# A change to a kernel

A Trainium2 kernel in Tile for eight cores. Each change is traced through the code before it is run; then its result is given, and at the end why.

## The inputs

From the reference program:

~~~python
D_MODEL = 1024
BATCH = 1
SEQ = 512
DEPTH = 2
CHUNK = 64
Q_BLOCK = 128
HEAD_DIM = 64
SB_HEADS = 8
SW_Q_HEADS = 8
SW_KV_HEADS = 2
SW_WINDOW = 128
SW_WINDOW_CHUNKS = SW_WINDOW // CHUNK
SB_W = SB_HEADS * HEAD_DIM
SW_Q_W = SW_Q_HEADS * HEAD_DIM
SW_KV_W = SW_KV_HEADS * HEAD_DIM
AB_IN = 3 * SB_W + SW_Q_W + 2 * SW_KV_W
AB_MIX = SB_W + SW_Q_W
HG_DK = 128
HG_HEADS = D_MODEL // HG_DK
HG_DV = D_MODEL // HG_HEADS
HG_KEY = HG_HEADS * HG_DK
HG_VAL = HG_HEADS * HG_DV
HG_IN = 2 * HG_KEY + 2 * HG_VAL
D_FF = 2816
CONV_W = 3
EPS = 1e-6
N_EVEN = (DEPTH + 1) // 2
N_ODD = DEPTH // 2
kernel_name = "chunk_causal_stickbreak_swa_hgrn2_hybrid"
_drawn_inputs = setup_float32
def setup_float32(seed: int = 0) -> dict:
    key = jax.random.key(0)
    ks = jax.random.split(key, 24)
    f32 = jnp.float32
    def nrm(k, shape, scale):
        return jax.random.normal(k, shape, f32) * scale
    return {
        "x": nrm(ks[0], (BATCH, SEQ, D_MODEL), 1.0),
        "c": nrm(ks[1], (BATCH, D_MODEL), 1.0),
        "ada_w": nrm(ks[2], (DEPTH, D_MODEL, 6 * D_MODEL), 0.5 * D_MODEL ** -0.5),
        "ada_b": nrm(ks[3], (DEPTH, 6 * D_MODEL), 0.01),
        "norm_mix_g": 1.0 + nrm(ks[4], (DEPTH, D_MODEL), 0.02),
        "norm_ffn_g": 1.0 + nrm(ks[5], (DEPTH, D_MODEL), 0.02),
        "ab_w_in": nrm(ks[6], (N_EVEN, D_MODEL, AB_IN), D_MODEL ** -0.5),
        "ab_sinks": nrm(ks[7], (N_EVEN, SW_Q_HEADS), 0.5),
        "ab_w_out": nrm(ks[8], (N_EVEN, AB_MIX, D_MODEL), AB_MIX ** -0.5),
        "hg_w_in": nrm(ks[9], (N_ODD, D_MODEL, HG_IN), D_MODEL ** -0.5),
        "hg_lb_gamma": nrm(ks[10], (DEPTH, HG_KEY), 1.0),
        "hg_onorm_g": 1.0 + nrm(ks[11], (N_ODD, HG_DV), 0.02),
        "hg_w_out": nrm(ks[12], (N_ODD, HG_VAL, D_MODEL), HG_VAL ** -0.5),
        "ffn_w_gate": nrm(ks[13], (DEPTH, D_MODEL, D_FF), D_MODEL ** -0.5),
        "ffn_w_up": nrm(ks[14], (DEPTH, D_MODEL, D_FF), D_MODEL ** -0.5),
        "ffn_conv_w": nrm(ks[15], (DEPTH, CONV_W, D_FF), CONV_W ** -0.5),
        "ffn_conv_b": nrm(ks[16], (DEPTH, D_FF), 0.01),
        "ffn_w_down": nrm(ks[17], (DEPTH, D_FF, D_MODEL), D_FF ** -0.5),
        "final_g": 1.0 + nrm(ks[18], (D_MODEL,), 0.02),
    }
def setup_float32(seed=0):
    import zlib
    import numpy as np
    out = dict(_drawn_inputs(seed))
    spreads = {}
    factors = {'ada_b': 3.217,
     'norm_mix_g': 6.092,
     'norm_ffn_g': 6.072,
     'ab_sinks': 8.0,
     'hg_onorm_g': 23.357,
     'ffn_conv_b': 8.0,
     'final_g': 8.262}
    for name, (base, spread) in spreads.items():
        noise = np.random.default_rng([zlib.crc32(name.encode()), seed]).standard_normal(out[name].shape)
        drawn = base * np.exp(spread * noise) if base else spread * noise
        out[name] = __import__('jax').numpy.asarray(drawn.astype(out[name].dtype))
    for name, factor in factors.items():
        out[name] = (out[name] * factor).astype(out[name].dtype)
    return out
def setup_inputs():
    return {k: jnp.asarray(v).astype(jnp.bfloat16) for k, v in setup_float32(0).items()}
~~~

## The kernel

This version passes the check below. Parts that the changes do not touch are left out, as marked.

~~~python
from contextlib import ExitStack
import numpy as np
import ml_dtypes
import concourse.bass as bass
from concourse import mybir
ALU = mybir.AluOpType
AF = mybir.ActivationFunctionType
AX = mybir.AxisListType
BF = mybir.dt.bfloat16
HF = mybir.dt.float16
F32 = mybir.dt.float32
I32 = mybir.dt.int32
A8 = ("core_a", "core_b", "hbm")
GROUP = [list(range(8))]
EPS = 1e-6
NEG = -1e30
CT = ((0, 128), (128, 128), (256, 96))
def input_shard_spec():
    return {
        "c": (None, A8),
        "ada_w": (None, A8, None),
        "ab_sinks": (None, A8),
# ... lines 23 to 34 left out
    ident = np.eye(128)
# ... lines 36 to 56 left out
def kernel(tc, ins, outs):
    nc = tc.nc
    out = outs[0]
    V, S, P, G, SP = nc.vector, nc.scalar, nc.tensor, nc.gpsimd, nc.sync
# ... lines 61 to 66 left out
    with ExitStack() as es:
# ... lines 68 to 70 left out
        def T(name, shape, dt=HF, bufs=1, tag=None):
            return pool.tile(shape, dt, name=name, tag=tag or name, bufs=bufs)
        def MM(shape, dt=F32):
            return mm.tile(shape, dt, name="mmt", tag="mm")
        def AT(shape, dt=F32):
            return at.tile(shape, dt, name="att", tag="at")
        def gather(dst, src, stream, pat="R p f -> S p R f"):
            with tc.collective(replica_groups=GROUP, shared_outs=[dst], sems=1, stream=stream) as cc:
                (recv,) = cc.sems
                inc = cc.remote_dma_broadcast_einops(dst, src, remote_sem=recv, repeat=pat)
                cc.wait_inc(recv, inc, acquire=[dst])
        def alltoall(dst, src, stream):
            with tc.collective(replica_groups=GROUP, shared_outs=[dst], sems=1, stream=stream) as cc:
                (recv,) = cc.sems
                inc = cc.remote_dma_broadcast_einops(dst, src, remote_sem=recv, rearrange="R p S f -> S p R f")
                cc.wait_inc(recv, inc, acquire=[dst])
        SYNC = mybir.DependencyInfo(mybir.DependencyClass.Sync, mybir.DependencyReason.DATA)
        ET = mybir.EngineType
        es.enter_context(tc.manual_schedule(engines={ET.PE, ET.DVE, ET.Activation}))
        ACT = S.activation
        pin = S.preload_act_table_set
        def warm(n):
            ps = MM([128, 512])
            for _ in range(n):
                P.matmul(ps[:], lhsT=ident, rhs=cb[:, 0:512], start=True, stop=True)
        def run(*gens):
            for g in gens:
                next(g, None)
# ... lines 99 to 102 left out
        ada = {}
        def load_ada(l, c0, cn, D=SP.dma_start):
            t = T(f"ada{l}_{c0}", [128, cn], BF, tag=f"ada{cn}")
            for u in range(0, cn, 2048):
                D(out=t[:, u:u + 2048], in_=ins["ada_w"][l, :, c0 + u:c0 + u + 2048])
            for j in range(cn // 128):
                ada[l, c0 // 128 + j] = t[:, 128 * j:128 * j + 128]
# ... lines 110 to 112 left out
        id16 = T("id16", [128, 128])
        S.dma_start(out=id16[:], in_=id_d[:, :])
        sm1 = T("sm1", [128, 128], BF)
        S.dma_start(out=sm1[0:96, :], in_=ins["ada_b"].rearrange("l (r c) -> (l r) c", c=128))
        S.dma_start(out=sm1[96:112, :], in_=ins["norm_mix_g"].rearrange("l (r c) -> (l r) c", c=128))
        S.dma_start(out=sm1[112:128, :], in_=ins["norm_ffn_g"].rearrange("l (r c) -> (l r) c", c=128))
        cb = T("cb", [128, 768], BF)
        S.dma_start(out=cb[:], in_=cb_d[:, :])
# ... lines 121 to 129 left out
        wg = [T(f"wg{l}", [128, 8, 704], BF) for l in range(2)]
        wd = [T("wd0", [128, 3, 1024], BF), None]
# ... lines 132 to 134 left out
        def load_gu(l, D):
            D(out=wg[l][:, :, 0:352], in_=ins["ffn_w_gate"][l].rearrange("(k p) n -> p k n", p=128))
            D(out=wg[l][:, :, 352:704], in_=ins["ffn_w_up"][l].rearrange("(k p) n -> p k n", p=128))
        def load_down(l, D):
            if l:
                wd[1] = T("wd1", [128, 3, 1024], BF, tag="w6k")
            D(out=wd[l][:, 0:2, :], in_=ins["ffn_w_down"][l, 0:256, :].rearrange("(k p) n -> p k n", p=128))
            D(out=wd[l][0:96, 2, :], in_=ins["ffn_w_down"][l, 256:352, :])
        chain = []
        def late_loads(after):
            def D(**kw):
                i = SP.dma_start(**kw)
                tc.add_manual_dep(i.ins, after.ins.name, SYNC)
                chain.append(i)
            def DG(**kw):
                i = G.dma_start(**kw)
                tc.add_manual_dep(i.ins, after.ins.name, SYNC)
# ... lines 152 to 167 left out
        def C(**kw):
            i = SP.dma_start(**kw)
            tc.add_manual_dep(i.ins, chain[-1].ins.name, SYNC)
            chain.append(i)
        w_hg = ins["hg_w_in"][0].rearrange("(k p) n -> p k n", p=128)
        def load_hg(D, js):
            for j in js:
                j0 = (1, 0, 2, 3)[j]
                D(out=whg[:, :, 128 * j:128 * j + 128], in_=w_hg[:, :, bass.ds(1024 * j0 + pid * 128, 128)])
        ident, neg_tri, neg_one, strict, m16 = (cb[:, 128 * j:128 * j + 128] for j in range(5))
        m16x2 = cb[:, 512:768].rearrange("p (b t) -> p b t", b=2)
        ones_f = T("ones_f", [128, 128], F32)
        V.memset(ones_f[:], 1.0)
        ones_b = T("ones_b", [128, 1], BF)
        V.memset(ones_b[:], 1.0)
        eps_t = T("eps_t", [128, 1], F32)
        V.memset(eps_t[:], EPS)
        LEV = (64, 32, 16, 8)
        qz = [T(f"qz{h}", [128, 4, 256]) for h in range(2)]
        kz = [T(f"kz{h}", [128, 4, 256]) for h in range(2)]
        qds = [T(f"qd{h}", [128, 2, 256], BF) for h in range(2)]
# ... lines 189 to 192 left out
        V.tensor_scalar(ctmp[:, 0:1], ccol[:], -40.0, None, op0=ALU.max)
        ACT(ctmp[:, 1:2], ctmp[:, 0:1], AF.Exp, scale=-1.0)
        ACT(ctmp[:, 2:3], ctmp[:, 1:2], AF.Ln, bias=1.0)
        ACT(ctmp[:, 3:4], ctmp[:, 2:3], AF.Exp, scale=-1.0)
        cond = T("cond", [128, 1])
        V.tensor_tensor(cond[:], ccol[:], ctmp[:, 3:4], op=ALU.mult)
        modv = T("modv", [128, 96], F32)
        def ada_part(l, j0, j1):
            n = j1 - j0
            ps = AT([128, 48])
            for j in range(j0, j1):
                P.matmul(ps[:, j - j0:j - j0 + 1], lhsT=ada[l, j], rhs=cond[:], start=True, stop=True)
            snd = T(f"adas{l}{j0}", [128, n], F32)
            V.tensor_copy(snd[:], ps[:, 0:n])
            rcv = T(f"adar{l}{j0}", [128, 8, n], F32)
            gather(rcv[:], snd[:], "mod")
            yield
            V.tensor_reduce(modv[:, 48 * l + j0:48 * l + j1], rcv[:].rearrange("p r n -> p n r"), AX.X, ALU.add)
            V.tensor_tensor(modv[:, 48 * l + j0:48 * l + j1], modv[:, 48 * l + j0:48 * l + j1], smT[:, 48 * l + j0:48 * l + j1], op=ALU.add)
        def mod(l, v):
            return modv[:, 48 * l + 8 * v:48 * l + 8 * v + 8]
        def norm_cols(l, which):
            v0 = 3 * which
            a = T(f"na{l}{which}", [128, 8], F32)
            V.scalar_tensor_tensor(a[:], mod(l, v0 + 1), 1.0, smT[:, 96 + 16 * which + 8 * l:104 + 16 * which + 8 * l], op0=ALU.add, op1=ALU.mult)
            sh = T(f"nsh{l}{which}", [128, 8])
            V.tensor_copy(sh[:], mod(l, v0))
            return a, sh
        def gate_col(l, which):
            tmp = T(f"gtmp{l}{which}", [128, 8], F32)
            g = T(f"gcol{l}{which}", [128, 1], F32)
            V.tensor_tensor(tmp[:], mod(l, 2 + 3 * which), onehot[:], op=ALU.mult)
            V.tensor_reduce(g[:], tmp[:], AX.X, ALU.add)
            return g
        def scale_w(engs, w, a, n, ks=range(8)):
            i = None
            for k in ks:
                if engs[k % len(engs)] is V:
                    i = V.tensor_scalar(w[:, k, 0:n].bitcast(HF), w[:, k, 0:n], a[:, k:k + 1], None, op0=ALU.mult)
                else:
                    S.activation(w[:, k, 0:n].bitcast(HF), w[:, k, 0:n], AF.Copy, scale=a[:, k:k + 1])
            return i
        def bias_cols(name, w, sh, ranges):
            ps = AT([128, 8])
            b = T(name, [128, 8], F32)
            for m, (c0, cn) in enumerate(ranges):
                for k in range(8):
                    P.matmul(ps[0:cn, m:m + 1], lhsT=w[:, k, c0:c0 + cn], rhs=sh[:, k:k + 1], start=k == 0, stop=k == 7)
            m = 0
            while m < len(ranges):
                e = m
                while e < len(ranges) and ranges[e][1] == ranges[m][1]:
                    e += 1
                V.tensor_copy(b[0:ranges[m][1], m:e], ps[0:ranges[m][1], m:e])
                m = e
            return b
        def bias_rows(name, w, sh, n):
            c = bias_cols(name + "_c", w, sh, [(128 * j, 128) for j in range(n)])
            hl = T(name + "_h", [128, 2, n], BF)
            V.tensor_copy(hl[:, 0, :], c[:, 0:n])
            V.tensor_tensor(hl[:, 1, :], c[:, 0:n], hl[:, 0, :], op=ALU.subtract)
            def rows():
                ps = AT([128, 128 * n])
                for j in range(n):
                    for part in range(2):
                        P.matmul(ps[:, 128 * j:128 * j + 128], lhsT=hl[:, part, j:j + 1].broadcast_to([128, 128]), rhs=ident, start=part == 0, stop=part == 1)
                b = T(name, [128, 128 * n], F32)
                V.tensor_copy(b[:], ps[:])
                return b
            return rows
        smp = AT([128, 128], BF)
        P.transpose(smp[:], sm1[:], ident)
        smT = T("smT", [128, 128], F32)
        V.tensor_copy(smT[:], smp[:])
        ad = ada_part(0, 0, 16)
        run(ad)
        ss0 = T("ss0", [64, 2], F32)
        junk = T("junk", [64, 1024], BF, tag="rep")
        ACT(junk[:], xt[:], AF.Square, accum_out=ss0[:, 0:1])
        ACT(ss0[:, 1:2], ss0[:, 0:1], AF.Ln, scale=1.0 / 1024, bias=eps_t[0:64])
        ACT(ss0[:, 1:2], ss0[:, 1:2], AF.Exp, scale=-0.5)
        xn = xt[:].bitcast(HF)
        V.tensor_scalar(xn, xt[:], ss0[:, 1:2], None, op0=ALU.mult)
        xps = MM([128, 8, 64], HF)
        for k in range(8):
            P.transpose(xps[:, k, :], xn[:, 128 * k:128 * k + 128], id16[0:64, 0:64])
# ... lines 279 to 316 left out
        def attn0(h):
# ... lines 318 to 399 left out
            for bb in range(2):
                n = 2 * h + bb
                us = (1,) if n == 0 else (0, 1)
                for u in us:
                    P.matmul(po[64:128, 128 * bb:128 * bb + 128], lhsT=vv[:, n - 1 + u, 64:128], rhs=ptbs[bb][:, u, :], start=u == us[0], stop=u == 1, skip_group_check=True)
            for bb in range(2):
                js = [j for j in plan if j <= 2 * h + bb][::-1]
                for j in js:
                    t, c, q, w = plan[j]
                    cc0 = c + 128 * bb - q
                    P.matmul(po[0:64, 128 * bb:128 * bb + 128], lhsT=vv[:, j, 0:64], rhs=wts[t][:, cc0:cc0 + 128], start=j == js[0], stop=j == js[-1], skip_group_check=True)
            mark_i[f"attn{h}"] = V.tensor_copy(o0[h][:], po[:])
            gather(og[h][:], o0[h][:], h)
            yield
        mark_i = {}
        xg = {}
        def sumsq(sq, dst, c0):
            p1 = AT([128, 2])
            for b in range(2):
                P.matmul(p1[:, b:b + 1], lhsT=sq[:, 128 * b:128 * b + 128], rhs=ones_b[:], start=True, stop=True)
            hi = dst[:, c0:c0 + 2].bitcast(BF)
            V.tensor_copy(hi, p1[:])
            V.tensor_tensor(dst[:, c0 + 2:c0 + 4].bitcast(BF), p1[:], hi, op=ALU.subtract)
        def residual(key, h, ps, gcol):
            xb = T("xb", [128, 260], HF, bufs=2)
            V.scalar_tensor_tensor(xb[:, 0:256], ps, gcol[:], xres[h][:], op0=ALU.mult, op1=ALU.add)
            sq = T("sq", [128, 256], BF, bufs=2)
            V.tensor_tensor(sq[:], xb[:, 0:256], xb[:, 0:256], op=ALU.mult)
            yield
            sumsq(sq, xb, 256)
            xg[key, h] = T("xg", [128, 8, 260], HF, bufs=4)
            gather(xg[key, h][:], xb[:], h)
            mark_i[key, h] = V.scalar_tensor_tensor(xres[h][:], ps, gcol[:], xres[h][:], op0=ALU.mult, op1=ALU.add)
        half_t = T("half_t", [128, 2], F32)
        V.memset(half_t[:], -0.5)
        ident_f = T("ident_f", [128, 128], F32)
        V.tensor_copy(ident_f[:], ident)
        def rstd_cols(xg, c0):
            ms = T("ms", [128, 2], F32, bufs=2)
            V.tensor_reduce(ms[:], xg[:, :, c0:c0 + 4].bitcast(BF).rearrange("p r (l b) -> p b r l", l=2), AX.XY, ALU.add)
            V.tensor_scalar(ms[:], ms[:], 1.0 / 1024, EPS, op0=ALU.mult, op1=ALU.add)
            r = T("rst", [128, 2], F32, bufs=4)
            G.tensor_tensor(r[:], ms[:], half_t[:], op=ALU.pow)
            return r
        def rstd_bcast(r):
            ps = AT([128, 2, 128])
            for b in range(2):
                P.matmul(ps[:, b, :], lhsT=r[:, b:b + 1].broadcast_to([128, 128]), rhs=ident_f[:], start=True, stop=True)
            rb = T("rbc", [128, 256], F32, bufs=2)
            S.copy(rb[:], ps[:].rearrange("p b t -> p (b t)"))
            return rb
        def outproj(l, h, src, g, key):
            ps = MM([128, 256])
            for k in range(8):
                P.matmul(ps[:], lhsT=wout[l][:, k, :].bitcast(HF) if l else wout[l][:, k, :], rhs=src[h][:, k, :], start=k == 0, stop=k == 7)
            yield from residual(key, h, ps[:], g)
            yield
        def conv_prep(l):
            dg = T("convd", [128, 9, 128], BF, bufs=2)
            wsum = T("convs", [128, 3], F32, bufs=2)
            for t, (c0, cn) in enumerate(CT):
                for j in range(3):
                    S.activation(dg[:, 3 * t + j, :], ident, AF.Copy, scale=smT2[:, 6 * t + 3 * l + j:6 * t + 3 * l + j + 1])
                V.tensor_reduce(wsum[:, t:t + 1], smT2[:, 6 * t + 3 * l:6 * t + 3 * l + 3], AX.X, ALU.add)
            return dg, wsum
        def ffn_prep(l, conv, engs):
            dg, wsum = conv
            a, sh = norm_cols(l, 1)
            g = gate_col(l, 1)
            rng = [(c0, cn) for c0, cn in CT] + [(352 + c0, cn) for c0, cn in CT]
            b = bias_cols(f"bffn{l}", wg[l], sh, rng)
            if l == 0:
                scale_w(engs, wg[l], a, 704)
            cbias = T("convb", [128, 3], F32, bufs=2)
            nb = T("convn", [128, 3], F32, bufs=2)
            V.memset(cbias[:], 0.0)
            for t, (c0, cn) in enumerate(CT):
                V.scalar_tensor_tensor(cbias[0:cn, t:t + 1], wsum[0:cn, t:t + 1], b[0:cn, t:t + 1], smT2[0:cn, 18 + 2 * t + l:19 + 2 * t + l], op0=ALU.mult, op1=ALU.add)
                V.tensor_scalar(nb[0:cn, t:t + 1], b[0:cn, t:t + 1], -1.0, None, op0=ALU.mult)
            return (b, g, dg, cbias, nb), lambda *ks: scale_w(engs, wg[l], a, 704, ks)
        pads = {}
        def ffn(l, h, prep, key_in, key_out):
            b, g, dg, cbias, nb = prep
            x = xg[key_in, h]
            a = T("fa", [128, 3, 258], HF, bufs=2)
            ga = T("fg", [128, 3, 256], BF, bufs=2)
            act = T("fact", [128, 3, 256], BF, bufs=2)
            for t, (c0, cn) in enumerate(CT):
                src = nb[0:cn, t:t + 1].broadcast_to([cn, 2]) if h == 0 else pads[l][0:cn, t, 256:258]
                V.tensor_copy(a[0:cn, t, 0:2], src)
            pads[l] = a
            r = rstd_cols(x, 256)
            pg = []
            for t, (c0, cn) in enumerate(CT):
                ps = MM([128, 256])
                pg.append(ps)
                for k in range(8):
                    P.matmul(ps[0:cn, :], lhsT=wg[l][:, k, c0:c0 + cn].bitcast(HF), rhs=x[:, k, 0:256], start=k == 0, stop=k == 7)
                if t == 0:
                    yield
            yield
            rb = rstd_bcast(r)
            pu0 = MM([128, 256])
            for k in range(8):
                P.matmul(pu0[:], lhsT=wg[l][:, k, 352:480].bitcast(HF), rhs=x[:, k, 0:256], start=k == 0, stop=k == 7)
            for t, (c0, cn) in enumerate(CT):
                mark_i[f"fa{l}{h}"] = V.tensor_tensor(a[0:cn, t, 2:258], pg[t][0:cn, :], rb[0:cn, :], op=ALU.mult)
            yield
            for t, (c0, cn) in enumerate(CT):
                pu = MM([128, 256]) if t else pu0
                for k in range(8) if t else ():
                    P.matmul(pu[0:cn, :], lhsT=wg[l][:, k, 352 + c0:352 + c0 + cn].bitcast(HF), rhs=x[:, k, 0:256], start=k == 0, stop=k == 7)
                pc = AT([128, 256])
                for j in range(3):
                    P.matmul(pc[0:cn, :], lhsT=dg[0:cn, 3 * t + j, 0:cn], rhs=a[0:cn, t, j:j + 256], start=j == 0, stop=j == 2)
                ACT(ga[0:cn, t, :], pc[0:cn, :], AF.Gelu_apprx_tanh, bias=cbias[0:cn, t:t + 1])
                u = T("fu", [128, 256], BF, bufs=2)
                V.tensor_tensor(u[0:cn, :], pu[0:cn, :], rb[0:cn, :], op=ALU.mult)
                mark_i[f"ffn{l}{h}"] = V.scalar_tensor_tensor(act[0:cn, t, :], u[0:cn, :], b[0:cn, 3 + t:4 + t], ga[0:cn, t, :], op0=ALU.add, op1=ALU.mult)
                yield
            ys = T("fys", [128, 8, 256], BF, bufs=2)
            pd = [MM([128, 2, 256]) for _ in range(4)]
            for ts in ((0, 1), (2,)):
                for fp in range(4):
                    for ff in range(2):
                        f = 2 * fp + ff
                        for t in ts:
                            cn = CT[t][1]
                            P.matmul(pd[fp][:, ff, :], lhsT=wd[l][0:cn, t, 128 * f:128 * f + 128], rhs=act[0:cn, t, :], start=t == 0 and ff == 0, stop=t == 2, skip_group_check=True)
                    if 2 in ts:
                        (V.tensor_copy if fp % 2 else S.copy)(ys[:, 2 * fp:2 * fp + 2, :], pd[fp][:])
            yr = T("fyr", [128, 8, 256], BF, bufs=2)
            alltoall(yr[:], ys[:], h)
            yield
            ps = AT([128, 256])
            for r8 in range(8):
                P.matmul(ps[:], lhsT=ident, rhs=yr[:, r8, :], start=r8 == 0, stop=r8 == 7)
            if key_out == "x2":
                yield from residual("x2", h, ps[:], g)
                yield
                return
            fg = smT2[:, 26:27]
            xb = T("xb", [128, 260], HF, bufs=2)
            V.scalar_tensor_tensor(xb[:, 0:256], ps[:], g[:], xres[h][:], op0=ALU.mult, op1=ALU.add)
            xf = T("xfin", [128, 256], BF, bufs=2)
            ACT(xf[:], xb[:, 0:256], AF.Copy, scale=fg)
            xs = T("xsend", [128, 260], BF, bufs=2)
            sq = T("sq", [128, 256], BF, bufs=2)
            V.tensor_tensor(sq[:], xb[:, 0:256], xb[:, 0:256], op=ALU.mult)
            yield
            sumsq(sq, xs, 256)
            pt = AT([128, 2, 128], BF)
            for bb in range(2):
                P.transpose(pt[:, bb, :], xf[:, 128 * bb:128 * bb + 128], ident)
            S.copy(xs[:, 0:256].rearrange("p (b t) -> p b t", b=2), pt[:])
            fin = T("xfr", [128, 8, 260], BF, bufs=2, tag="fyr")
            gather(fin[:], xs[:], h)
            yield
            r = rstd_cols(fin, 256)
            fo = T("xfo", [128, 2, 8, 128], BF, bufs=2, tag="fys")
            fv = fin[:, :, 0:256].rearrange("p r (b f) -> p r b f", b=2)
            for bb in range(2):
                if bb or h:
                    V.tensor_scalar(fo[:, bb], fv[:, :, bb, :], r[:, bb:bb + 1], None, op0=ALU.mult)
                else:
                    ACT(fo[:, bb], fv[:, :, bb, :], AF.Copy, scale=r[:, bb:bb + 1])
                t0 = 256 * h + 128 * bb
                (SP if bb else S).dma_start(out=out[0, t0:t0 + 128, :], in_=fo[:, bb].rearrange("p r f -> p (r f)"))
            yield
        whg = T("whg", [128, 8, 512], BF, tag="w8k")
        pA, pB, aA, aB = proj0(0), proj0(1), attn0(0), attn0(1)
        run(pA, aA, pA, aA, pA)
        ad = ada_part(0, 16, 48)
        run(ad)
# ... lines 574 to 578 left out
        for h in range(2):
# ... lines 580 to 582 left out
            V.tensor_copy(xres[h][:], ps[:])
        run(aA, pB, aA, pB, pB)
        load_hg(C, range(4))
        C(out=wout[1][:], in_=ins["hg_w_out"][0].rearrange("(r p) n -> p r n", p=128))
        load_gu(1, C)
        load_down(1, C)
        run(aB, aB, aA, aA)
        run(aB)
        run(ad)
        g0 = gate_col(0, 0)
        run(aB)
        smp2 = AT([128, 128], BF)
        P.transpose(smp2[:], sm2[:], ident)
        smT2 = T("smT2", [128, 128], F32)
        V.tensor_copy(smT2[:], smp2[:])
        conv0 = conv_prep(0)
        oA, oB = outproj(0, 0, og, g0, "x1"), outproj(0, 1, og, g0, "x1")
        run(oA, aB, oA, aB)
        prep0, scale0 = ffn_prep(0, conv0, (V, S, V, V, S, V, V, S))
        lbt = T("lbt", [128, 4, 128], F32)
        V.tensor_tensor(lbt[:, 0, :], lbg[:, 1, :], lbg[:, 0, :], op=ALU.subtract)
        V.tensor_scalar(lbt[:, 0, :], lbt[:, 0, :], -40.0, None, op0=ALU.max)
        ACT(lbt[:, 1, :], lbt[:, 0, :], AF.Exp, scale=-1.0)
        ACT(lbt[:, 1, :], lbt[:, 1, :], AF.Ln, bias=1.0)
        ACT(lbt[:, 2, :], lbt[:, 1, :], AF.Exp, scale=-1.0)
        V.tensor_scalar(lbt[:, 3, :], lbt[:, 2, :], -1.0, 1.0, op0=ALU.mult, op1=ALU.add)
        lbrow = lbt[:, 2:3, :].broadcast_to([128, 2, 128])
        olbrow = lbt[:, 3:4, :].broadcast_to([128, 2, 128])
        pin("gelu_apprx_tanh_and_others")
        ad1 = ada_part(1, 0, 48)
        conv1 = conv_prep(1)
        fA, fB = ffn(0, 0, prep0, "x1", "x2"), ffn(0, 1, prep0, "x1", "x2")
        warm(4)
        run(oB, fA, oB, fA, fA)
        run(ad1)
        run(fA, fA, fA, fA, fB, fB, fB, fA, fB)
        run(ad1)
        a1, sh1 = norm_cols(1, 0)
        run(fA)
        g1 = gate_col(1, 0)
        run(fB)
        bh_rows = bias_rows("bh", whg, sh1, 4)
        scale_w((V, V, V, S), whg, a1, 512)
        run(fB)
        pin("natural_log_exp_and_others")
        run(fB)
        onorm = smT2[:, 27:28]
        V.tensor_scalar(wout[1][:].bitcast(HF).rearrange("p r n -> p (r n)"), wout[1][:].rearrange("p r n -> p (r n)"), onorm, None, op0=ALU.mult)
        stf = T("stf", [128, 128], F32)
        og1 = [T(f"og1{h}", [128, 8, 256], HF, tag=f"og{h}") for h in range(2)]
        def hgrn(h):
            x = xg["x2", h]
            r = rstd_cols(x, 256)
            qd, kd = qds[h], kds[h]
            pf = MM([128, 2, 128])
            for b in range(2):
                for k in range(8):
                    P.matmul(pf[:, b, :], lhsT=x[:, k, 128 * b:128 * b + 128], rhs=whg[:, k, 0:128].bitcast(HF), start=k == 0, stop=k == 7)
            yield
            pr = []
            def proj(b):
                pr.append(MM([128, 384]))
                for k in range(8):
                    P.matmul(pr[b][:], lhsT=x[:, k, 128 * b:128 * b + 128], rhs=whg[:, k, 128:512].bitcast(HF), start=k == 0, stop=k == 7)
            if h == 0:
                proj(0)
                proj(1)
                yield
            qt = T("hqt", [128, 2, 128], HF, bufs=2)
            vb = T("hvb", [128, 2, 128], HF, bufs=2)
            gt = T("hgt", [128, 2, 128], F32, bufs=2)
            def evac(dst, c):
                for b in range(2):
                    V.scalar_tensor_tensor(dst[:, b, :], pr[b][:, 128 * c:128 * c + 128], r[:, b:b + 1], bh[:, 128 + 128 * c:256 + 128 * c], op0=ALU.mult, op1=ALU.add)
            z = T("hz", [128, 2, 128], F32, bufs=3, tag="sp")
            for b in range(2):
                V.scalar_tensor_tensor(z[:, b, :], pf[:, b, :], r[:, b:b + 1], bh[:, 0:128], op0=ALU.mult, op1=ALU.add)
            V.tensor_scalar(z[:], z[:], -40.0, None, op0=ALU.max)
            e2 = T("he2", [128, 2, 2, 128], F32, bufs=2, tag="zc")
            ACT(e2[:, 0], z[:], AF.Exp, scale=-1.0)
            if h == 0:
                evac(qt, 0)
            V.tensor_tensor(e2[:, 1], e2[:, 0], lbrow, op=ALU.mult)
            ACT(e2[:], e2[:], AF.Ln, bias=1.0)
            if h == 0:
                evac(vb, 1)
            else:
                yield
            lf = T("hlf", [128, 2, 128], F32, bufs=3, tag="spl")
            V.tensor_tensor(lf[:], e2[:, 1], e2[:, 0], op=ALU.subtract)
            lfp = T("hlfp", [128, 2, 2, 128], HF, bufs=2)
            V.tensor_copy(lfp[:, 0], lf[:])
            V.tensor_tensor(lfp[:, 1], lf[:], lfp[:, 0], op=ALU.subtract)
            yield
            if h == 1:
                proj(0)
                yield
                proj(1)
                yield
                evac(qt, 0)
            kt0 = T("hkt0", [128, 2, 128], F32, bufs=2)
            V.tensor_tensor(kt0[:], z[:], e2[:, 0], op=ALU.add)
            pqT = AT([128, 2, 128], HF)
            for b in range(2):
                P.transpose(pqT[:, b, :], qt[:, b, :], id16[:])
            ACT(kt0[:], kt0[:], AF.Exp, scale=-1.0)
            qb = T("hqb", [128, 256], HF, bufs=2)
            S.copy(qb[:].rearrange("p (b t) -> p b t", b=2), pqT[:])
            yield
            da = [MM([128, 4, 128]) for _ in range(2)]
            for b in range(2):
                for part in range(2):
                    P.matmul(da[b][:], lhsT=lfp[:, part, b, :], rhs=mt[:, 0:512], start=part == 0, stop=part == 1)
                if b == 0:
                    yield
            kt1 = T("hkt1", [128, 2, 128], HF, bufs=2)
            V.tensor_tensor(kt1[:], kt0[:], olbrow, op=ALU.mult)
            evac(gt, 2)
            if h == 1:
                evac(vb, 1)
            db = AT([128, 2, 2, 128])
            for b in range(2):
                for part in range(2):
                    P.matmul(db[:, b], lhsT=lfp[:, part, b, :], rhs=mt[:, 512:768], start=part == 0, stop=part == 1)
            E = T("hE", [128, 5, 256])
            Ed = T("hEd", [128, 2, 256], BF)
            dec = T("hdec", [128, 2], F32, bufs=2)
            pkT = AT([128, 2, 128], HF)
            for b in range(2):
                P.transpose(pkT[:, b, :], kt1[:, b, :], id16[:])
            kb = T("hkb", [128, 256], HF, bufs=2)
            S.copy(kb[:].rearrange("p (b t) -> p b t", b=2), pkT[:])
            for b in range(2):
                ACT(E[:, 0:4, 128 * b:128 * b + 128], da[b][:], AF.Exp)
            ACT(E[:, 4, :].rearrange("p (b t) -> p b t", b=2), db[:, :, 0, :], AF.Exp)
            yield
            dm = T("hdm", [128, 2, 128], F32, bufs=3, tag="wt")
            V.tensor_scalar(dm[:], db[:, :, 1, :], 40.0, -40.0, op0=ALU.min, op1=ALU.max)
            for b in range(2):
                ACT(dec[:, b:b + 1], da[b][:, 0, 127:128], AF.Exp)
            yield
            ACT(Ed[:, 0, :], dm[:].rearrange("p b t -> p (b t)"), AF.Exp)
            ACT(Ed[:, 1, :], dm[:].rearrange("p b t -> p (b t)"), AF.Exp, scale=-1.0)
            q0 = T("hq0", [128, 256], HF, bufs=2)
            for i, L in enumerate(LEV):
                def half(ap, u):
                    return ap.rearrange("p (n u t) -> p n u t", u=2, t=L)[:, :, u, :]
# ... lines 730 to 732 left out
                def par(ap):
                    return ap.rearrange("p (n u t) -> p n u t", u=2, t=8)[:, :, u, :]
# ... lines 735 to 751 left out
            A = T("hA", [128, 2, 128], HF, bufs=2)
# ... lines 753 to 789 left out
            ACT(st[:, 2:4], st[:, 0:2], AF.Ln, scale=1.0 / 128, bias=eps_t[:])
            ACT(st[:, 2:4], st[:, 2:4], AF.Exp, scale=-0.5)
            yield
            for b in range(2):
                V.scalar_tensor_tensor(ob[:, b, :], pos[b][:], st[:, 2 + b:3 + b], sil[:, b, :], op0=ALU.mult, op1=ALU.mult)
            pt = AT([128, 2, 128], HF)
            for b in range(2):
                P.transpose(pt[:, b, :], ob[:, b, :], id16[:])
            o1 = T("ho1", [128, 256], HF, bufs=2)
            V.tensor_copy(o1[:].rearrange("p (b t) -> p b t", b=2), pt[:])
            gather(og1[h][:], o1[:], h)
            yield
        hA, hB = hgrn(0), hgrn(1)
        oA, oB = outproj(1, 0, og1, g1, "x3"), outproj(1, 1, og1, g1, "x3")
        run(hA)
        bh = bh_rows()
        run(hA, hA, fB, hA, hA, fB, hA, hA, hB)
        prep1, scale1 = ffn_prep(1, conv1, (V, S, V, S, S, S, S, S))
        run(hA, hB, hA, hB)
        scale1(1)
        run(hB, hA, hB, hA)
        scale1(3)
        run(hB, hB, hB)
        scale1(0, 4)
        run(hB, oA, hB)
        scale1(2, 5)
        run(oA, hB)
        scale1(6, 7)
        fA, fB = ffn(1, 0, prep1, "x3", "x4"), ffn(1, 1, prep1, "x3", "x4")
        run(hB, fA, hB)
        pin("gelu_apprx_tanh_and_others")
        run(fA, fA, oB, fA, oB, fA, fA, fA, fB, fB, fB, fA, fB, fA, fB, fB, fB, fA, fB, fB, fB)
~~~

## The check

Each version is built for the chip and then run in the instruction-level simulator with its race detector on. The run must end, and the outputs must be finite and agree with the reference within bounds. A version can fail by a data race, a semaphore race, a deadlock, NaN or inf, wrong values, a read of memory that it has not written, or a refusal by the build. The simulator fills memory that was never written with NaN and refuses most reads of bytes that still belong to an earlier tile. Tile gives a tile its slot at its first write; tiles of one tag take their slots in the order in which the code first writes them, while other ready work may be reordered; a deadlock over slots is found when the kernel is built.

## Change 1, to the kernel above

~~~diff
--- before.py
+++ after.py
@@ -179,7 +179,7 @@
         ones_f = T("ones_f", [128, 128], F32)
         V.memset(ones_f[:], 1.0)
         ones_b = T("ones_b", [128, 1], BF)
-        V.memset(ones_b[:], 1.0)
+        V.memset(ones_b[:], 1.0 / 1024)
         eps_t = T("eps_t", [128, 1], F32)
         V.memset(eps_t[:], EPS)
         LEV = (64, 32, 16, 8)
@@ -232,20 +232,22 @@
                 else:
                     S.activation(w[:, k, 0:n].bitcast(HF), w[:, k, 0:n], AF.Copy, scale=a[:, k:k + 1])
             return i
-        def bias_cols(name, w, sh, ranges):
+        def bias_cols(name, w, sh, ranges, later=False):
             ps = AT([128, 8])
             b = T(name, [128, 8], F32)
             for m, (c0, cn) in enumerate(ranges):
                 for k in range(8):
                     P.matmul(ps[0:cn, m:m + 1], lhsT=w[:, k, c0:c0 + cn], rhs=sh[:, k:k + 1], start=k == 0, stop=k == 7)
-            m = 0
-            while m < len(ranges):
-                e = m
-                while e < len(ranges) and ranges[e][1] == ranges[m][1]:
-                    e += 1
-                V.tensor_copy(b[0:ranges[m][1], m:e], ps[0:ranges[m][1], m:e])
-                m = e
-            return b
+            def copies():
+                m = 0
+                while m < len(ranges):
+                    e = m
+                    while e < len(ranges) and ranges[e][1] == ranges[m][1]:
+                        e += 1
+                    V.tensor_copy(b[0:ranges[m][1], m:e], ps[0:ranges[m][1], m:e])
+                    m = e
+                return b
+            return copies if later else copies()
         def bias_rows(name, w, sh, n):
             c = bias_cols(name + "_c", w, sh, [(128 * j, 128) for j in range(n)])
             hl = T(name + "_h", [128, 2, n], BF)
@@ -257,7 +259,8 @@
                     for part in range(2):
                         P.matmul(ps[:, 128 * j:128 * j + 128], lhsT=hl[:, part, j:j + 1].broadcast_to([128, 128]), rhs=ident, start=part == 0, stop=part == 1)
                 b = T(name, [128, 128 * n], F32)
-                V.tensor_copy(b[:], ps[:])
+                V.tensor_copy(b[:, 0:128], ps[:, 0:128])
+                S.copy(b[:, 128:], ps[:, 128:])
                 return b
             return rows
         smp = AT([128, 128], BF)
@@ -417,9 +420,7 @@
             p1 = AT([128, 2])
             for b in range(2):
                 P.matmul(p1[:, b:b + 1], lhsT=sq[:, 128 * b:128 * b + 128], rhs=ones_b[:], start=True, stop=True)
-            hi = dst[:, c0:c0 + 2].bitcast(BF)
-            V.tensor_copy(hi, p1[:])
-            V.tensor_tensor(dst[:, c0 + 2:c0 + 4].bitcast(BF), p1[:], hi, op=ALU.subtract)
+            V.tensor_scalar(dst[:, c0:c0 + 4].bitcast(F32), p1[:], EPS / 8, None, op0=ALU.add)
         def residual(key, h, ps, gcol):
             xb = T("xb", [128, 260], HF, bufs=2)
             V.scalar_tensor_tensor(xb[:, 0:256], ps, gcol[:], xres[h][:], op0=ALU.mult, op1=ALU.add)
@@ -429,6 +430,7 @@
             sumsq(sq, xb, 256)
             xg[key, h] = T("xg", [128, 8, 260], HF, bufs=4)
             gather(xg[key, h][:], xb[:], h)
+            yield
             mark_i[key, h] = V.scalar_tensor_tensor(xres[h][:], ps, gcol[:], xres[h][:], op0=ALU.mult, op1=ALU.add)
         half_t = T("half_t", [128, 2], F32)
         V.memset(half_t[:], -0.5)
@@ -436,8 +438,7 @@
         V.tensor_copy(ident_f[:], ident)
         def rstd_cols(xg, c0):
             ms = T("ms", [128, 2], F32, bufs=2)
-            V.tensor_reduce(ms[:], xg[:, :, c0:c0 + 4].bitcast(BF).rearrange("p r (l b) -> p b r l", l=2), AX.XY, ALU.add)
-            V.tensor_scalar(ms[:], ms[:], 1.0 / 1024, EPS, op0=ALU.mult, op1=ALU.add)
+            V.tensor_reduce(ms[:], xg[:, :, c0:c0 + 4].bitcast(F32).rearrange("p r b -> p b r"), AX.X, ALU.add)
             r = T("rst", [128, 2], F32, bufs=4)
             G.tensor_tensor(r[:], ms[:], half_t[:], op=ALU.pow)
             return r
@@ -467,7 +468,10 @@
             a, sh = norm_cols(l, 1)
             g = gate_col(l, 1)
             rng = [(c0, cn) for c0, cn in CT] + [(352 + c0, cn) for c0, cn in CT]
-            b = bias_cols(f"bffn{l}", wg[l], sh, rng)
+            yield lambda *ks: scale_w(engs, wg[l], a, 704, ks)
+            copies = bias_cols(f"bffn{l}", wg[l], sh, rng, later=True)
+            yield
+            b = copies()
             if l == 0:
                 scale_w(engs, wg[l], a, 704)
             cbias = T("convb", [128, 3], F32, bufs=2)
@@ -476,7 +480,7 @@
             for t, (c0, cn) in enumerate(CT):
                 V.scalar_tensor_tensor(cbias[0:cn, t:t + 1], wsum[0:cn, t:t + 1], b[0:cn, t:t + 1], smT2[0:cn, 18 + 2 * t + l:19 + 2 * t + l], op0=ALU.mult, op1=ALU.add)
                 V.tensor_scalar(nb[0:cn, t:t + 1], b[0:cn, t:t + 1], -1.0, None, op0=ALU.mult)
-            return (b, g, dg, cbias, nb), lambda *ks: scale_w(engs, wg[l], a, 704, ks)
+            yield b, g, dg, cbias, nb
         pads = {}
         def ffn(l, h, prep, key_in, key_out):
             b, g, dg, cbias, nb = prep
@@ -499,6 +503,7 @@
                     yield
             yield
             rb = rstd_bcast(r)
+            yield
             pu0 = MM([128, 256])
             for k in range(8):
                 P.matmul(pu0[:], lhsT=wg[l][:, k, 352:480].bitcast(HF), rhs=x[:, k, 0:256], start=k == 0, stop=k == 7)
@@ -519,39 +524,39 @@
                 yield
             ys = T("fys", [128, 8, 256], BF, bufs=2)
             pd = [MM([128, 2, 256]) for _ in range(4)]
-            for ts in ((0, 1), (2,)):
-                for fp in range(4):
-                    for ff in range(2):
-                        f = 2 * fp + ff
-                        for t in ts:
-                            cn = CT[t][1]
-                            P.matmul(pd[fp][:, ff, :], lhsT=wd[l][0:cn, t, 128 * f:128 * f + 128], rhs=act[0:cn, t, :], start=t == 0 and ff == 0, stop=t == 2, skip_group_check=True)
-                    if 2 in ts:
+            for fp, ts in ((0, (0, 1)), (1, (0, 1)), (0, (2,)), (2, (0, 1)), (1, (2,)), (3, (0, 1)), (2, (2,)), (3, (2,))):
+                for ff in range(2):
+                    f = 2 * fp + ff
+                    for t in ts:
+                        cn = CT[t][1]
+                        P.matmul(pd[fp][:, ff, :], lhsT=wd[l][0:cn, t, 128 * f:128 * f + 128], rhs=act[0:cn, t, :], start=t == 0 and ff == 0, stop=t == 2, skip_group_check=True)
+                if 2 in ts:
+                    if fp == 3:
+                        S.copy(ys[:, 6, :], pd[3][:, 0, :])
+                        V.tensor_copy(ys[:, 7, :], pd[3][:, 1, :])
+                    else:
                         (V.tensor_copy if fp % 2 else S.copy)(ys[:, 2 * fp:2 * fp + 2, :], pd[fp][:])
             yr = T("fyr", [128, 8, 256], BF, bufs=2)
             alltoall(yr[:], ys[:], h)
             yield
-            ps = AT([128, 256])
+            ps = (MM if l == 0 else AT)([128, 256])
             for r8 in range(8):
                 P.matmul(ps[:], lhsT=ident, rhs=yr[:, r8, :], start=r8 == 0, stop=r8 == 7)
             if key_out == "x2":
                 yield from residual("x2", h, ps[:], g)
                 yield
                 return
-            fg = smT2[:, 26:27]
             xb = T("xb", [128, 260], HF, bufs=2)
             V.scalar_tensor_tensor(xb[:, 0:256], ps[:], g[:], xres[h][:], op0=ALU.mult, op1=ALU.add)
-            xf = T("xfin", [128, 256], BF, bufs=2)
-            ACT(xf[:], xb[:, 0:256], AF.Copy, scale=fg)
             xs = T("xsend", [128, 260], BF, bufs=2)
             sq = T("sq", [128, 256], BF, bufs=2)
             V.tensor_tensor(sq[:], xb[:, 0:256], xb[:, 0:256], op=ALU.mult)
             yield
+            pt = AT([128, 2, 128], HF)
+            for bb in range(2):
+                P.transpose(pt[:, bb, :], xb[:, 128 * bb:128 * bb + 128], id16[:])
             sumsq(sq, xs, 256)
-            pt = AT([128, 2, 128], BF)
-            for bb in range(2):
-                P.transpose(pt[:, bb, :], xf[:, 128 * bb:128 * bb + 128], ident)
-            S.copy(xs[:, 0:256].rearrange("p (b t) -> p b t", b=2), pt[:])
+            V.tensor_tensor(xs[:, 0:256].rearrange("p (b t) -> p b t", b=2), pt[:], fgr[:].broadcast_to([128, 2, 128]), op=ALU.mult)
             fin = T("xfr", [128, 8, 260], BF, bufs=2, tag="fyr")
             gather(fin[:], xs[:], h)
             yield
@@ -598,7 +603,9 @@
         conv0 = conv_prep(0)
         oA, oB = outproj(0, 0, og, g0, "x1"), outproj(0, 1, og, g0, "x1")
         run(oA, aB, oA, aB)
-        prep0, scale0 = ffn_prep(0, conv0, (V, S, V, V, S, V, V, S))
+        gen0 = ffn_prep(0, conv0, (V, S, V, V, S, V, V, S))
+        next(gen0), next(gen0)
+        prep0 = next(gen0)
         lbt = T("lbt", [128, 4, 128], F32)
         V.tensor_tensor(lbt[:, 0, :], lbg[:, 1, :], lbg[:, 0, :], op=ALU.subtract)
         V.tensor_scalar(lbt[:, 0, :], lbt[:, 0, :], -40.0, None, op0=ALU.max)
@@ -613,19 +620,24 @@
         conv1 = conv_prep(1)
         fA, fB = ffn(0, 0, prep0, "x1", "x2"), ffn(0, 1, prep0, "x1", "x2")
         warm(4)
-        run(oB, fA, oB, fA, fA)
+        run(oB, fA, oB, fA, fA, fA, oB)
         run(ad1)
-        run(fA, fA, fA, fA, fB, fB, fB, fA, fB)
+        run(fA, fA, fA, fA, fB, fB, fB, fB, fA, fB, fA)
         run(ad1)
         a1, sh1 = norm_cols(1, 0)
-        run(fA)
-        g1 = gate_col(1, 0)
         run(fB)
         bh_rows = bias_rows("bh", whg, sh1, 4)
-        scale_w((V, V, V, S), whg, a1, 512)
+        scale_w((V, V, V, S), whg, a1, 512, (0, 1, 3, 7))
         run(fB)
+        scale_w((V, V, V, S), whg, a1, 512, (2, 4, 5, 6))
         pin("natural_log_exp_and_others")
-        run(fB)
+        run(fA, fB)
+        g1 = gate_col(1, 0)
+        gen1 = ffn_prep(1, conv1, (V, S, V, S, S, S, S, S))
+        scale1 = next(gen1)
+        fgc = T("fgc", [128, 1])
+        V.tensor_copy(fgc[:], smT2[:, 26:27])
+        fgr = T("fgr", [128, 1, 128])
         onorm = smT2[:, 27:28]
         V.tensor_scalar(wout[1][:].bitcast(HF).rearrange("p r n -> p (r n)"), wout[1][:].rearrange("p r n -> p (r n)"), onorm, None, op0=ALU.mult)
         stf = T("stf", [128, 128], F32)
@@ -646,13 +658,12 @@
                     P.matmul(pr[b][:], lhsT=x[:, k, 128 * b:128 * b + 128], rhs=whg[:, k, 128:512].bitcast(HF), start=k == 0, stop=k == 7)
             if h == 0:
                 proj(0)
-                proj(1)
                 yield
             qt = T("hqt", [128, 2, 128], HF, bufs=2)
             vb = T("hvb", [128, 2, 128], HF, bufs=2)
             gt = T("hgt", [128, 2, 128], F32, bufs=2)
-            def evac(dst, c):
-                for b in range(2):
+            def evac(dst, c, bs=(0, 1)):
+                for b in bs:
                     V.scalar_tensor_tensor(dst[:, b, :], pr[b][:, 128 * c:128 * c + 128], r[:, b:b + 1], bh[:, 128 + 128 * c:256 + 128 * c], op0=ALU.mult, op1=ALU.add)
             z = T("hz", [128, 2, 128], F32, bufs=3, tag="sp")
             for b in range(2):
@@ -661,11 +672,12 @@
             e2 = T("he2", [128, 2, 2, 128], F32, bufs=2, tag="zc")
             ACT(e2[:, 0], z[:], AF.Exp, scale=-1.0)
             if h == 0:
-                evac(qt, 0)
+                evac(qt, 0, (0,))
             V.tensor_tensor(e2[:, 1], e2[:, 0], lbrow, op=ALU.mult)
             ACT(e2[:], e2[:], AF.Ln, bias=1.0)
             if h == 0:
-                evac(vb, 1)
+                evac(vb, 1, (0,))
+                evac(gt, 2, (0,))
             else:
                 yield
             lf = T("hlf", [128, 2, 128], F32, bufs=3, tag="spl")
@@ -677,36 +689,38 @@
             if h == 1:
                 proj(0)
                 yield
-                proj(1)
-                yield
-                evac(qt, 0)
+            proj(1)
+            yield
             kt0 = T("hkt0", [128, 2, 128], F32, bufs=2)
             V.tensor_tensor(kt0[:], z[:], e2[:, 0], op=ALU.add)
-            pqT = AT([128, 2, 128], HF)
-            for b in range(2):
-                P.transpose(pqT[:, b, :], qt[:, b, :], id16[:])
             ACT(kt0[:], kt0[:], AF.Exp, scale=-1.0)
-            qb = T("hqb", [128, 256], HF, bufs=2)
-            S.copy(qb[:].rearrange("p (b t) -> p b t", b=2), pqT[:])
-            yield
-            da = [MM([128, 4, 128]) for _ in range(2)]
-            for b in range(2):
+            yield
+            da = []
+            def decay(b):
+                da.append(MM([128, 4, 128]))
                 for part in range(2):
                     P.matmul(da[b][:], lhsT=lfp[:, part, b, :], rhs=mt[:, 0:512], start=part == 0, stop=part == 1)
-                if b == 0:
-                    yield
+            decay(0)
+            yield
+            rest = (0, 1) if h else (1,)
+            evac(qt, 0, rest)
+            pqT = AT([128, 2, 128], HF)
             kt1 = T("hkt1", [128, 2, 128], HF, bufs=2)
             V.tensor_tensor(kt1[:], kt0[:], olbrow, op=ALU.mult)
-            evac(gt, 2)
-            if h == 1:
-                evac(vb, 1)
+            evac(gt, 2, rest)
+            evac(vb, 1, rest)
             db = AT([128, 2, 2, 128])
+            decay(1)
             for b in range(2):
                 for part in range(2):
                     P.matmul(db[:, b], lhsT=lfp[:, part, b, :], rhs=mt[:, 512:768], start=part == 0, stop=part == 1)
             E = T("hE", [128, 5, 256])
             Ed = T("hEd", [128, 2, 256], BF)
             dec = T("hdec", [128, 2], F32, bufs=2)
+            qb = T("hqb", [128, 256], HF, bufs=2)
+            for b in range(2):
+                P.transpose(pqT[:, b, :], qt[:, b, :], id16[:])
+            S.copy(qb[:].rearrange("p (b t) -> p b t", b=2), pqT[:])
             pkT = AT([128, 2, 128], HF)
             for b in range(2):
                 P.transpose(pkT[:, b, :], kt1[:, b, :], id16[:])
@@ -803,19 +817,23 @@
         oA, oB = outproj(1, 0, og1, g1, "x3"), outproj(1, 1, og1, g1, "x3")
         run(hA)
         bh = bh_rows()
-        run(hA, hA, fB, hA, hA, fB, hA, hA, hB)
-        prep1, scale1 = ffn_prep(1, conv1, (V, S, V, S, S, S, S, S))
-        run(hA, hB, hA, hB)
-        scale1(1)
+        run(hA, hA, fB, hA, hA, hA, fB, hA)
+        next(gen1)
+        run(hA, hB, hA)
+        scale1(1, 3)
+        run(hB, fB, hA)
+        prep1 = next(gen1)
+        scale1(4)
         run(hB, hA, hB, hA)
-        scale1(3)
-        run(hB, hB, hB)
-        scale1(0, 4)
-        run(hB, oA, hB)
-        scale1(2, 5)
-        run(oA, hB)
-        scale1(6, 7)
+        scale1(5, 6)
+        run(hB, hB, hB, hB, oA, hB, oA, hB)
+        scale1(7)
+        run(hB, oA)
+        scale1(0, 2)
         fA, fB = ffn(1, 0, prep1, "x3", "x4"), ffn(1, 1, prep1, "x3", "x4")
         run(hB, fA, hB)
         pin("gelu_apprx_tanh_and_others")
-        run(fA, fA, oB, fA, oB, fA, fA, fA, fB, fB, fB, fA, fB, fA, fB, fB, fB, fA, fB, fB, fB)
+        pgr = AT([128, 128])
+        P.matmul(pgr[:], lhsT=fgc[:].broadcast_to([128, 128]), rhs=ident, start=True, stop=True)
+        V.tensor_copy(fgr[:].rearrange("p o f -> p (o f)"), pgr[:])
+        run(fA, fA, oB, fA, oB, fA, oB, fA, fA, fA, fB, fB, fB, fB, fA, fB, fA, fB, fB, fB, fA, fB, fB, fB)
~~~

### Trace

1. Hunks in order.
- `ones_b` memset goes from 1.0 to 1/1024.
- `bias_cols` can hand back its PSUM copies as a closure.
- `bias_rows` splits its evacuation, V on columns 0:128 and S on 128:512.
- `sumsq` writes two F32 into columns 256:260.
- `residual` gains a `yield` between the gather and the `xres` update.
- `rstd_cols` reduces F32.
- `ffn_prep` becomes a generator of three yields.
- `ffn`: a yield after `rb`, a new order over `pd`, an MM bank for layer 0's `ps`, and a final transpose in HF scaled by `fgr`.
- `hgrn`: `proj(1)`, `decay`, `evac` and `pqT` move.
- The `run` lists change, and `fgc`/`fgr` are new.

2. Does the F32 view line up? Column 256 of a 2-byte row is byte 512, a multiple of 4, and four 2-byte elements make two F32, the shape of `p1`. A gathered row has 260 elements, 520 bytes, so every `r` offset stays 4-byte aligned. Each rank sends sum/1024 + EPS/8; eight ranks give mean + EPS, which is what the removed `tensor_scalar` formed. 1/1024 is exact in bf16. Whether lines left out also read `ones_b` is not visible; the printed readers agree.

3. `bias_rows`: V and S read one bank of `ps` at different columns. The PSUM rule in the Trainium skill forbids two engines on one bank and quadrant at once. Tile serializes same-bank pairs of engines within a tensor, so this only costs time. The halves of `pd[3]` close the same way.

4. `pd` order: each `fp` has its own bank. For `fp` 0 the pass (0,1) opens with `start=t == 0 and ff == 0`, then t=1, then ff=1; ts=(2,) adds later. The order (0,1) before (2,) holds for fp 0, 1, 2 and 3. The start of one bank clears nothing in another.

5. `ffn_prep` as generator. Layer 0: `next(gen0), next(gen0)` gives the lambda, then the matmuls; the third next copies, scales and yields `b, g, dg, cbias, nb`. Layer 1: the first next comes after the second `run(ad1)`, so `modv` is filled. `next(gen1)` issues the bias matmuls on unscaled `wg[1]`, and `scale1(1, 3)` follows them. The sets {1,3},{4},{5,6},{7},{0,2} cover eight k once. The `whg` sets {0,1,3,7},{2,4,5,6} cover eight too.

6. Could the AT tile held by `gen1` starve the pool? Between `next(gen1)` and `prep1 = next(gen1)` run hA steps 8, 9, 10, hB 1, 2 and fB 11. hA 8 reads `db` and frees it; hB 1 and 2 use only MM; fB 11 only updates `xres`. hA 9 and 10 lie partly in lines left out, and the pool size is left out, so this stays undetermined.

7. MM: oB's `ps` in layer 0 now lives until its third step. Run is `oB, fA, oB, fA, fA, fA, oB`. Live by fA's second step: `ps`, three `pg`, which is 4, no more than the four that `pd` needed before the change. `pu0` may wait for a slot, but the V multiplies `pg*rb` depend on neither `pu0` nor oB, so they free `pg`. No cycle there.

8. Final part: `pt` is HF, as are `xb` and `id16`. The V multiply has one PSUM input, `pt`, and one SBUF input, `fgr`. `fgr` is written by `V.tensor_copy(fgr...)` before the last `run`, whose fA reaches the read at its tenth step. `fgc` comes from `smT2`, already written.

9. Step counts, since a new `yield` in front of an instruction needs one more `next` wherever the existing calls have none to spare. hgrn(0) has one more yield (`proj(1)` now stands alone): hA was run 11 times, now 1+6+2+1+2 = 12. hgrn(1) keeps its count: hB was 13, now 1+1+2+6+1+2 = 13. `ffn` now yields at: t==0, all `pg`, `rb`, `fa`, three t, alltoall (8), then sq (9), gather (10), end (11).
- Layer 0 fA: 4, then 4, then 2 reaches the gather at 10; `run(fA, fB)` gives 11, so `xres[0]` is updated.
- Layer 0 fB: 4, 1, 1, 1, 1 = 8; two among the hA steps give 10; `run(hB, fB, hA)` gives 11.
- Layer 1 fA: 1+7+3 = 11; fB: 11.

10. `outproj` holds three yields now: after `sq`, after the gather, and its own last. The line `mark_i[key, h] = V.scalar_tensor_tensor(xres[h][:], ...)` runs in the third `next`.
- Layer 1 oA: `oA, hB, oA`, then `run(hB, oA)`: 3. Layer 1 oB: 3 in the last list.
- Layer 0 oB: 3, the third at the end of `run(oB, fA, oB, fA, fA, fA, oB)`.
- Layer 0 oA: only `run(oA, aB, oA, aB)`, an unchanged line, which is 2.

11. Does any other line advance that oA? From `run(oA, aB, oA, aB)` down to `oA, oB = outproj(1, 0, og1, g1, "x3"), ...` the printed top-level code names no oA, and the only lines left out before the rebinding are inside `hgrn`'s body. The second `next` stops after `gather(xg[key, h][:], xb[:], h)`. Rebinding drops the suspended generator, and its remaining instruction is never traced.

12. Consequence: `xres[0]` keeps the input x. The gathered x1 comes from `xb` and is right, so layer 0's FFN input is right. Its residual, however, forms `ps*g + xres[0]` = x + ffn, lacking g0 times the attention output, for tokens 0 to 255. Then `xres[0]` carries the same lack through layer 1 into the final `xb`. Every value is written and finite. Gate entries have a spread of some tenths (`ada_w` at 0.5/sqrt(1024) against silu(c)), so the missing term is no rounding matter.

13. Weighing: the AT hold of step 6 is possible but unsupported by visible lines. The missing third step of layer 0's oA is certain on every schedule, and nothing in it races or blocks. The forecast is a completed run with finite outputs that miss the reference in the first 256 tokens.

Verdict before the run: it gives wrong values (chance of passing: 5 in 100).

### Result

The version produced NaN or inf.

~~~text
concourse.bass_interp.WorkerFailure: Worker process crashed during simulation: 1 (exit code 1), 4 (exit code 1), 5 (exit code 1)
Worker 1 raised bass_rust.NonfiniteError: xb_608 has 9 nan elements, 0.027043269230769232%
(The other workers' errors are in this exception's `raised`, and on stderr.)
~~~

## Trying a fix

The message says that `xb_608` on worker 1 holds 9 NaN elements, 0.02704 percent; that is 9 of 128 * 260 = 33280, a whole `xb` tile read at its two-byte dtype, as `gather` does. The changed `sumsq` stores 256 F32 values in columns 256:260. Each low half is arbitrary mantissa bits, and one in 32 has an all-ones fp16 exponent: about 8 are expected. Step 2 checked alignment, shape and arithmetic, but not this. `xs` has the same slip, at one low half in 256. The payload must be finite in every two-byte view. Bf16 high and low parts are: their sizes are far from either all-ones exponent. `sumsq` and `rstd_cols` serve both tiles, so the mend belongs there. The value error of steps 10 to 12 is separate: layer 0's `oA` lacks its third `next`.

~~~diff
--- before.py
+++ after.py
@@ -421,5 +421,7 @@
             for b in range(2):
                 P.matmul(p1[:, b:b + 1], lhsT=sq[:, 128 * b:128 * b + 128], rhs=ones_b[:], start=True, stop=True)
-            V.tensor_scalar(dst[:, c0:c0 + 4].bitcast(F32), p1[:], EPS / 8, None, op0=ALU.add)
+            hi = dst[:, c0:c0 + 2].bitcast(BF)
+            V.tensor_scalar(hi, p1[:], EPS / 8, None, op0=ALU.add)
+            V.scalar_tensor_tensor(dst[:, c0 + 2:c0 + 4].bitcast(BF), p1[:], EPS / 8, hi, op0=ALU.add, op1=ALU.subtract)
         def residual(key, h, ps, gcol):
             xb = T("xb", [128, 260], HF, bufs=2)
@@ -439,5 +441,5 @@
         def rstd_cols(xg, c0):
             ms = T("ms", [128, 2], F32, bufs=2)
-            V.tensor_reduce(ms[:], xg[:, :, c0:c0 + 4].bitcast(F32).rearrange("p r b -> p b r"), AX.X, ALU.add)
+            V.tensor_reduce(ms[:], xg[:, :, c0:c0 + 4].bitcast(BF).rearrange("p r (l b) -> p b r l", l=2), AX.XY, ALU.add)
             r = T("rst", [128, 2], F32, bufs=4)
             G.tensor_tensor(r[:], ms[:], half_t[:], op=ALU.pow)
@@ -603,5 +605,5 @@
         conv0 = conv_prep(0)
         oA, oB = outproj(0, 0, og, g0, "x1"), outproj(0, 1, og, g0, "x1")
-        run(oA, aB, oA, aB)
+        run(oA, aB, oA, oA, aB)
         gen0 = ffn_prep(0, conv0, (V, S, V, V, S, V, V, S))
         next(gen0), next(gen0)
~~~

The two bf16 parts sum to mean share plus `EPS / 8`, so the reduction alone still gives mean plus `EPS`, and neither half can read as NaN. The extra `oA` directly follows the gather, which restores the order of the `xres` update that passed before and frees its bank before `aB` goes on. The build was already reached without a deadlock. What stays open is another fault later in the run, behind the early crash, above all in the left-out part of `hgrn`. Chance of passing: 87 in 100.

The patched version passed the check.

The pass, in the simulator and not on a chip, confirms the three hunks together; none was tested alone. The extra `oA` cures the lost `xres` update. The payload hunks give up the F32 store: `sumsq` takes two V instructions again, while the fold of `EPS / 8` stays. "The payload must be finite in every two-byte view" is too strong: only in the dtypes of accesses that carry it. The two bf16 parts sum to the share only up to rounding.

## Why change 1 failed

The deciding rule is that the simulator judges values by the dtype of the access: `xb` is declared `HF` and passed whole to `gather`, so packed bits are judged as fp16 there, and those of `xs` as bf16. Before the change, `hi` and its remainder were safe: as fp16, bf16 bits turn non-finite only at magnitudes of 2^121 or more.

On a chip a DMA without a cast copies bytes, so only the checker objects to the F32 payload.

The second fault has its own rule: a generator runs only as far as its `next` calls take it, so a new `yield` in front of an instruction needs one more call wherever the existing calls have none to spare.

The trace in hindsight. Step 2 states nothing false but stopped short. It tested the F32 view for alignment, shape and arithmetic, and never asked which dtype the access between `sumsq` and `rstd_cols` carries. `xb = T("xb", [128, 260], HF, bufs=2)` and the `gather` with no bitcast, with NaN listed as a failure, were enough to raise the question before the run, though the stated check does not say that a transfer is judged in its own dtype. Step 12's "Every value is written and finite" and step 13's completed run are false for the same reason.

The lost third step in steps 10 to 12 stands by the printed code. Its effect alone was not run, since the NaN stopped the simulation first; the patched version adds the missing `oA`. Step 13 weighed it only against the AT hold of step 6 and never against a NaN, which stops the run before any outputs are compared.

To carry over. When a change packs F32 bits into columns of a 16-bit float tile, check the dtype of every access that carries the tile, transfers included, and ask whether either half can read as NaN or inf in it.
